# A change to a kernel

A Trainium2 kernel in raw Bass. Each change is traced through the code before it is run; then its result is given, and at the end why.

## The inputs

From the reference program:

~~~python
D_MODEL = 1024
BATCH = 1
SEQ = 512
DEPTH = 1
HEAD_DIM = 64
A_HEADS = 6
A_BRANCHES = ((128, 1), (512, 4), (2048, 16))
B_HEADS = 4
B_KEY_DIM = 32
B_VAL_DIM = 64
B_GATE_RANK = 16
B_GATE_TAU = 16.0
B_CHUNK = 16
C_HEADS = 6
C_BLOCK = 256
C_TOPK = 3
C_QCHUNK = 16
REL_BUCKETS = 32
REL_MAX_DIST = 2048
D_FF = 4 * D_MODEL
EPS = 1e-6
NEG_INF = -1e30
A_WIDTH = A_HEADS * HEAD_DIM
B_QK = B_HEADS * B_KEY_DIM
B_WIDTH = B_HEADS * B_VAL_DIM
C_WIDTH = C_HEADS * HEAD_DIM
MIX_WIDTH = A_WIDTH + B_WIDTH + C_WIDTH
IN_SIZES = (A_WIDTH, A_WIDTH, A_WIDTH, B_QK, B_QK, B_WIDTH, B_WIDTH, B_GATE_RANK, C_WIDTH, C_WIDTH, C_WIDTH)
IN_WIDTH = sum(IN_SIZES)
DEPTH_2 = 2
GRID_W = 64
CTX_LEN = 256
MLA_HEADS = 8
QK_NOPE = 64
QK_ROPE = 32
V_HEAD = 64
Q_LORA = 384
KV_LORA = 256
AXIS_ROPE = QK_ROPE // 2
ROPE_BASE = 10000.0
Q_BLOCK = 128
FNET_GROUPS = 4
FNET_GROUP_W = 64
FNET_W = FNET_GROUPS * FNET_GROUP_W
HYENA_W = 256
HYENA_CONV = 3
FILTER_EMB = 33
FILTER_ORDER = 64
OFF_Q = 0
def setup_inputs(seed=0):
    out = dict(first_inputs(seed))
    for name, value in second_inputs(seed + 1).items():
        if name != "x":
            out[name + "_2"] = value
    return out
def setup_inputs(seed=0):
    import zlib
    import numpy as np
    out = dict(_drawn_inputs(seed))
    spreads = {}
    factors = {'norm1_w': 3.53,
     'gla_b_a': 3.81,
     'gla_norm_w': 8.0,
     'norm2_w': 3.112,
     'final_norm_w': 2.7,
     'ctx_2': 4.752,
     'norm1_g_2': 3.416,
     'q_norm_g_2': 8.0,
     'kv_norm_g_2': 8.0,
     'hy_conv_b_2': 8.0,
     'hy_b1_2': 7.602,
     'hy_freq_2': 8.0,
     'hy_b2_2': 5.654,
     'norm2_g_2': 4.334}
    for name, (base, spread) in spreads.items():
        noise = np.random.default_rng([zlib.crc32(name.encode()), seed]).standard_normal(out[name].shape)
        drawn = base * np.exp(spread * noise) if base else spread * noise
        out[name] = __import__('jax').numpy.asarray(drawn.astype(out[name].dtype))
    for name, factor in factors.items():
        out[name] = (out[name] * factor).astype(out[name].dtype)
    return out
~~~

## The kernel

This version passes the check below. Parts that the changes do not touch are left out, as marked.

~~~python
import math
from contextlib import ExitStack
import numpy as np
import concourse.bass as bass
from concourse import mybir
F32 = mybir.dt.float32
F32R = mybir.dt.float32r
ALU = mybir.AluOpType
ACT = mybir.ActivationFunctionType
AX = mybir.AxisListType
P = 128
D = 1024
KT = D // P
S = 512
SC = 256
T2 = S + SC
DH = 64
EPS = 1e-6
A_HEADS = 6
B_HEADS, B_DK, B_DV, B_RANK, B_CHUNK, B_TAU = 4, 32, 64, 16, 16, 16.0
C_HEADS = 6
NCHUNK = S // B_CHUNK
REL_BUCKETS, REL_MAX = 32, 2048
# ... lines 24 to 26 left out
NOPE, ROPE = 64, 32
QL, KVL = 384, 256
HY = 256
SLOT = 1024
RING = 5
SPLIT_RING = 4
AHEAD = 2
GROUP = 4
NGROUP = 32 // GROUP
# ... lines 36 to 65 left out
    which = j // 16 * 8 + j % 8
    c["rope"] = np.tile(np.cos(ang)[:, which].T, (P // ROPE, 1))
# ... lines 68 to 75 left out
CONSTS = ["ident", "row", "spread", "mean64", "in_chunk", "not_first", "bucket_of", "log_reach", "rope", "rope_sin", "sign", "dft64"]
CONST_W = {"ident": P, "row": 11, "spread": P, "mean64": P, "in_chunk": P // B_CHUNK, "not_first": S,
# ... lines 78 to 92 left out
        step = 4 if L == S else 2
# ... lines 94 to 104 left out
        lo, hi = math.log(1e-2) / 1.5, math.log(1e-2) / 0.3
# ... lines 106 to 114 left out
    flat, at = [], {}
    for k, rows in out.items():
        at[k] = (len(flat), len(rows), rows[0].shape[1])
# ... lines 118 to 122 left out
def vec_plan():
    plan, at = {}, 0
# ... lines 125 to 129 left out
        at += n
# ... lines 131 to 137 stand in the diff
        self.sems, self.counts, self.at = {}, {}, {}
    def sem(self, name):
# ... lines 140 to 142 left out
    def did(self, name, key):
        name, part = PART_OF.get(name, (name, None))
        key = key if part is None else (part, key)
        assert (name, key) not in self.at, (name, key)
        self.counts[name] = self.counts.get(name, 0) + 1
        self.at[name, key] = self.counts[name]
        return self.sem(name), 1
    def when(self, name, key):
        name, part = PART_OF.get(name, (name, None))
        key = key if part is None else (part, key)
        return self.sem(name), (self.known[name, key] if self.known else 1)
class Dmas:
    def __init__(self, sem):
        self.sem, self.total = sem, 0
    def did(self):
        self.total += 16
        return self.sem, 16
def build(nc, dr, out_t, plan, known):
    with ExitStack() as top:
        led = Ledger(nc, top, known)
        did, when = led.did, led.when
# ... lines 164 to 171 left out
        WS = keep("weight_split", [P, SPLIT_RING, 2, SLOT], F32R)
        squares_at = free_at[0]
        SQ = keep("squares", [P, 2, T2])
        SQF = keep("shifted", [P, T2])
        X = keep("residual", [P, KT, T2])
        C = {n: keep("c_" + n, [P, CONST_W[n]]) for n in CONSTS if n not in ("bucket_of", "log_reach", "rope_sin")}
        vecs = keep("vecs", [P, VECS])
        MOD = keep("modulation", [P, 2, 2, 48])
        GS = keep("gain_scale", [P, 2, 2, 2, KT])
        gain_12 = keep("gain_of_both_norms", [P, KT])
        rs = keep("row_stats", [P, 1])
        norms = keep("filter_norms", [P, 2, 2])
        small = {name: keep("s_" + name, [P, cols]) for name, cols in (
            ("rel_bias", A_HEADS + C_HEADS), ("w_a2", P), ("fw1", 128), ("fw2", 128), ("fw3", 1024))}
        small_rows = {"rel_bias": REL_BUCKETS, "w_a2": B_RANK, "fw1": 33, "fw2": 64, "fw3": 64}
        arena = free_at[0] + 127 & ~127
        def place(name, shape, offset, dtype=F32):
            assert arena + offset + 4 * int(np.prod(shape[1:])) <= nc.sbuf_usable_end, name
            return nc.alloc_sbuf_tensor_at(name, shape, dtype, offset=arena + offset)
# ... lines 191 to 217 left out
        act_tmp_1 = place("hidden_tmp_1", [P, 2, S], 65536)
        squares_2 = place("squares_with_gain", [P, 2, S], 69632)
# ... lines 220 to 222 left out
        LAT = place("latents", [P, 5, T2], 0)
        KR = place("k_rope", [P, T2], 15360)
# ... lines 225 to 232 stand in the diff
        FE = place("fourier_even", [P, 512], 59424)
        FA = place("fourier_mid", [P, T2 // P, 512], 61472)
        VH = place("v_heads", [P, 2, MH * 2 * DH], 73760, F32R)
        OC = place("spectrum_odd", [P, 2, 512], 18432)
# ... lines 237 to 255 left out
        psum = top.enter_context(nc.psum_tensor("psum", [P, 8, 512], F32))
        X1, XB = [(0, S)], [(0, S), (S, T2)]
# ... lines 258 to 262 left out
        def vec(name, i=0, rows=P):
            return vecs[0:rows, VEC[name][0] + i:VEC[name][0] + i + 1]
        def bank(b, w=512, n=1):
            if n == 1:
                return psum[:, b, 0:w]
            return psum[:, b:b + 2, :].rearrange("p b w -> p (b w)")[:, 0:w]
# ... lines 269 to 275 left out
        bank_of = {}
        loads, load_at, split_at, split_use, done_with, next_split = [], {}, {}, {}, {}, {}
        inputs_first, inputs_rest, inputs_strips = (Dmas(led.sem("inputs_" + n)) for n in ("first", "rest", "strips"))
        inputs_context, inputs_late = Dmas(led.sem("inputs_context")), Dmas(led.sem("inputs_late"))
# ... lines 280 to 295 left out
        def lo_of(j):
            return "split_lo_pool" if j % 3 == 2 else "split_lo_vec"
        FINAL = 3 * P
        def sum_rows(nt, c):
            return FU[0:nt, 0, 0:P] if c == FINAL else SQ[0:nt, 1, c:c + P]
# ... lines 301 to 357 left out
        def mix_1_lo(t):
            return "mix1_pool" if OUT_ORDER.index(t) % 2 else "mix1_vec", ("lo", t)
# ... lines 360 to 417 left out
        IN2 = [(9, "conv", 2), (11, "conv", 4), (10, "conv", 3), (12, "conv", 5), (13, "rope", 0), (0, "latent", 0), (1, "latent", 1),
               (2, "latent", 2), (3, "latent", 3), (4, "latent", 4), (5, "fourier", 0), (6, "fourier", 1), (7, "conv", 0), (8, "conv", 1)]
        def two_on(name, m):
            return load_at[name(m + AHEAD)] if m + AHEAD < KT else load_at[name(m)] + AHEAD
        def in2_span(l, i):
            _, kind, j = IN2[i]
            return XB if kind == "rope" or kind == "latent" and j > 2 else ranges_of(l)
# ... lines 425 to 443 left out
        def tensor_program(pe):
# ... lines 445 to 447 left out
            def take(n=1, pool=None):
                kind = pool or ("pair" if n == 2 else "one")
                banks = pools.get(kind) or ([0, 2, 4, 6] if n == 2 else list(range(8)))
                b = banks[next_bank[kind] % len(banks)]
                next_bank[kind] += 1
                if pool is None:
                    next_bank["one" if n == 2 else "pair"] = (b + n) % 8 if n == 2 else (b // 2 + 1) % 4
                return b
            def wait_bank(*banks):
                for b in banks:
                    for name, key in freed.pop(b, ()):
                        pe.wait_ge(*when(name, key))
            def use_load(name, index, width=SLOT, split=False):
                i = len(loads)
                load_at[name, index] = i
                if split:
                    split_at[i] = len(split_use)
                    split_use[split_at[i]] = None
                loads.append((name, index, width, split))
                return i
            def keep_busy(n):
                b = take()
# ... lines 470 to 477 stand in the diff
                    for n, (squares, name, key) in enumerate(planes):
                        if n and idle:
                            keep_busy(idle)
                        pe.wait_ge(*when(name, key))
                        for t in range(nt):
                            m = pe.matmul(psum[0:nt, b, c:c + P], C["row"][:, 5 - t:5 - t + nt], squares[:, t * P:(t + 1) * P],
                                          start=n + t == 0, stop=n == len(planes) - 1 and t == nt - 1)
                m.then_inc(*did(tag + "_pe", "sums"))
                freed[b] = [freed_by]
            def sums_and_last(tag, sums, last, lo, hi, c=0):
                return (hi - lo) // P, c, [(sums[:, lo:hi], tag + "_vec", ("sum", KT - 2)), (last[:, lo:hi], tag + "_act", ("square", KT - 1))]
            def on_all_partitions(tag, nt, what="spread", c=0, r0=0, n=None, b=None):
                if b is None:
                    b = take(n or 2)
                    wait_bank(*range(b, b + (n or 2)))
                bank_of[tag, what] = b
                pe.wait_ge(*when(tag + "_vec", ("inverse", c)))
                for t in range(nt):
                    m = pe.matmul(psum[:, b + r0 + t // 4, t % 4 * P:(t % 4 + 1) * P], C["ident"][0:nt, t:t + 1].broadcast_to([nt, P]), sum_rows(nt, c),
                                  start=True, stop=True)
                    if t % 4 == 3 or t == nt - 1:
                        m.then_inc(*did(tag + "_pe", (what, r0 + t // 4)))
                return b
# ... lines 501 to 540 left out
            def product(tag, tiles, x, ranges, x_ready, evac, pool=None, order=range(KT)):
# ... lines 542 to 550 left out
                for k in range(KT):
                    for (i, _), b, load in zip(tiles, bs, at):
                        j = split_at[load]
                        w = WS[:, j % SPLIT_RING, :, order[k] * P:(order[k] + 1) * P]
                        if k == 0:
                            pe.wait_ge(*when(lo_of(j), j))
# ... lines 557 to 563 stand in the diff
                            split_use[j] = (tag, i)
                            for r in range(len(ranges)):
# ... lines 566 to 778 left out
            def mixers():
# ... lines 780 to 820 left out
                for _ in out:
                    pass
# ... lines 823 to 828 stand in the diff
                                sums_at, spread_at = (1, 4) if len(ranges) > 1 else (2, 6)
                                pair_in_parts(tag + "_up", [(f, w1(f)) for f in fs], HS, norm_tag, up_evac, sums_at, spread_at)
# ... lines 831 to 834 left out
                    elif g > 0:
                        for m in range(0, KT, 2):
                            j = split_at[use_load(*w2(g - 1, m // 2), split=True)]
                            pe.wait_ge(*when(lo_of(j), j))
# ... lines 839 to 845 stand in the diff
                                        pe.wait_ge(*when(tag + "_vec", ("lo", f, last_up(ranges, f))))
                                    w = WS[:, j % SPLIT_RING, :, (i * GROUP + jj) * P:(i * GROUP + jj + 1) * P]
# ... lines 848 to 880 left out
            def block_1():
# ... lines 882 to 884 left out
                for i in range(2, PARTED):
# ... lines 886 to 900 stand in the diff
                for lo, hi, nm in streams_of(l):
                    L, tag = hi - lo, f"filt{l}{nm}"
                    nt = L // P
# ... lines 904 to 944 left out
            def in_projection_2(l, norm_tag):
# ... lines 946 to 949 left out
                next(filt)
# ... lines 951 to 958 stand in the diff
                        bank_of[tag, i] = b
                    at = [use_load(*w, split=True) for _, w in pair]
                    steps = product_as_made(tag, pair, HS_2, X1, lambda k: part_ready(norm_tag + "a", k), evac, bs, at)
# ... lines 962 to 966 left out
                for i in range(2, 14):
                    if l and i == 4:
# ... lines 969 to 975 stand in the diff
                    if i == 10:
                        b = on_all_partitions(f"qn{l}", hi_all // P)
# ... lines 978 to 982 left out
            def mid(l):
# ... lines 984 to 1086 left out
                def back(lo, hi, nm):
                    L = hi - lo
# ... lines 1089 to 1219 left out
                    yield from product_as_made(out, tiles, HS_T2, halves_of(l), lambda i: ((f"mix2_{l}_act", ("hi", i)), mix2_lo(l, i)),
                                               lambda m, r: (out + "_vec", ("add", m, last_piece(halves_of(l), r))), bs, at, MIX2)
# ... lines 1222 to 1259 left out
        def vector_program(ve):
# ... lines 1261 to 1273 left out
            def square_sum(tag, n, buf, tmp, a, z):
                if n == 0 or n == KT - 1 and tag in LAST_APART:
                    return
                ve.wait_ge(*when(tag + "_act", ("square", n)))
                if n > 1:
                    ve.wait_ge(*when(tag + "_vec", ("sum", n - 1)))
                ve.tensor_tensor(buf[:, 0, a:z], buf[:, 0, a:z], tmp[:, a:z], ALU.add).then_inc(*did(tag + "_vec", ("sum", n)))
# ... lines 1281 to 1287 left out
                ve.tensor_tensor(SQ[:, 0, a:z], SQ[:, 0, a:z], SQ[:, 1, a:z], ALU.add).then_inc(*did(square_tag(norm, n, p) + "_vec", ("sum", n)))
# ... lines 1289 to 1295 left out
            def inverse(tag, nt, c=0):
                x = sum_rows(nt, c)
                ve.wait_ge(*when(tag + "_act", ("root", c)))
                ve.reciprocal(x, x).then_inc(*did(tag + "_vec", ("inverse", c)))
# ... lines 1300 to 1306 stand in the diff
                            ve.wait_ge(*when(tag + "_pe", (what, r)))
# ... lines 1308 to 1313 left out
                for t in range(KT):
                    if t + 1 < KT:
                        scaled(t + 1)
                    if t % 2:
                        yield
# ... lines 1319 to 1325 stand in the diff
                            ve.scalar_tensor_tensor(out=lo, in0=tmp, scalar=shift(t, r), in1=hi.bitcast(F32), op0=ALU.add,
                                                    op1=ALU.subtract).then_inc(*did(tag + "_vec", ("lo", t, r)))
# ... lines 1328 to 1333 left out
                        ve.scalar_tensor_tensor(out=x[:, a:z], in0=x[:, a:z], scalar=gain(t), in1=bank(bank_of[tag, "spread"] + r, z - a),
                                                op0=ALU.mult, op1=ALU.mult).then_inc(*did(tag + "_vec", ("scaled", t, r)))
# ... lines 1336 to 1347 left out
            def modulation():
                yield
                for n in range(48):
                    yield
                    ve.wait_ge(mod_sem[n % 4], 16 * (n // 4 + 1))
                    if n == 0:
                        ve.wait_ge(mod_cond, 32)
                    for v in range(2):
                        if n + v:
                            ve.wait_ge(*when("mod_vec", ("dot", n - 1, 1) if v == 0 else ("dot", n, 0)))
                        ve.tensor_tensor_reduce(out=mod_scratch[:, :], in0=mod_ring[:, n % 4, :], in1=cond[:, v, :], scale=1.0, scalar=0.0, op0=ALU.mult,
                                                op1=ALU.add, accum_out=MOD[:, 0, v, n:n + 1]).then_inc(*did("mod_vec", ("dot", n, v)))
                b0 = VEC["bmod_0"][0]
                ve.wait_ge(*when("mod_vec", ("dot", 47, 1)))
                for v in range(2):
                    ve.tensor_tensor(MOD[:, 0, v, :], MOD[:, 0, v, :], vecs[:, b0:b0 + 48], ALU.add).then_inc(*did("mod_vec", ("bias", v)))
                    ve.wait_ge(*when("mod_vec", ("bias", v)))
                    for w in range(2):
                        gains(0, v, w)
# ... lines 1367 to 1632 left out
                                ve.tensor_tensor(x, ps, x, ALU.add).then_inc(*did(tag + "_vec", ("add", m, p)))
# ... lines 1634 to 1637 left out
            def mlp(tag, w1, w2, HS, G, act_tmp, ranges, gate, work, sums, gained=None, next_norm=None):
                hi = ranges[-1][1]
                for g in range(NGROUP + 1):
# ... lines 1641 to 1658 left out
                    elif g > 0:
                        for m in range(0, KT, 2):
                            stage(*w2(g - 1, m // 2))
                            for i in range(2):
                                for p, (r, a, z, c) in enumerate(pieces_of(ranges)):
# ... lines 1664 to 1667 left out
                                    x, ps = X[:, m + i, a:z], psum[:, bank_of[tag, "down", g - 1, m + i] + r, c:c + z - a]
                                    if gate is None:
                                        ve.tensor_tensor(x, ps, x, ALU.add).then_inc(*did(tag + "_vec", ("down", g - 1, m + i, p)))
# ... lines 1671 to 1680 stand in the diff
            def add_down(tag, m, p, norm, gate):
                g, (_, a, z) = NGROUP - 1, parts_of(norm)[p]
# ... lines 1683 to 1687 left out
            def second_down(gate, gain, shift):
# ... lines 1689 to 1701 left out
                split_lo(last + 3)
# ... lines 1703 to 1723 stand in the diff
                mixers()
                out_projection("out1", lambda m: ("w_out1", m), X1, "n2", None, HS_T1, lambda t, r: vec("norm2", t), None)
                mlp("mlp1", lambda f: ("w_ff1", f), lambda g, m: ("w_ff2", (g, m)), HS_T1, G1, act_tmp_1, X1, None, beside_mlp(), "n3", "n3g")
                between_blocks()
            def filters(l):
                yield
                saved = 0
                for si, (lo, hi, nm) in enumerate(streams_of(l)):
                    L, tag = hi - lo, f"filt{l}{nm}"
                    nt = L // P
                    def sine(which, dst, ps, bias_name):
                        d, n_ = dst[0:64, 0:L], fturns[0:64, 0:L]
                        ve.tensor_scalar(d, ps, vec(bias_name, 0, 64), vec(f"ffr_{l}", 0, 64), ALU.add, ALU.mult).then_inc(*did(tag + "_vec", ("sine", which)))
                        magic = 1.5 * 2 ** 23
                        ve.wait_ge(*when(tag + "_vec", ("sine", which)))
                        ve.tensor_scalar(n_, d, 1.0 / (2 * math.pi), magic, ALU.mult, ALU.add).then_inc(*did(tag + "_vec", ("turns", which)))
                        ve.wait_ge(*when(tag + "_vec", ("turns", which)))
                        ve.tensor_scalar(n_, n_, magic, None, ALU.subtract).then_inc(*did(tag + "_vec", ("whole", which)))
# ... lines 1742 to 1748 left out
                            ve.scalar_tensor_tensor(out=d, in0=n_, scalar=-c, in1=d, op0=ALU.mult, op1=ALU.add).then_inc(*did(tag + "_vec", ("less", which, i)))
                        ve.wait_ge(*when(tag + "_vec", ("less", which, 2)))
                        ve.tensor_scalar(d, d, 3.1415925, -3.1415925, ALU.min, ALU.max).then_inc(*did(tag + "_vec", ("angle", which)))
# ... lines 1752 to 1780 left out
                                ve.tensor_tensor(fh1[:, :], fh1[:, :], fraw[:, j, :], ALU.add).then_inc(*did(tag + "_vec", ("abs", t)))
# ... lines 1782 to 1785 left out
            def in_projection_2(l):
# ... lines 1787 to 1793 left out
                def conv(i, j):
                    for r, (a, z) in enumerate(RG):
                        ps = psum[:, bank_of[tag, i] + r, 0:z - a]
# ... lines 1797 to 1804 left out
                    ve.tensor_tensor(U[:, 2 + i, 0:hi_all], U[:, 2 + i, 0:hi_all], U[:, 4 + i, 0:hi_all], ALU.mult).then_inc(*did(tag + "_vec", ("z", i)))
                def rope_key(i):
                    a, z = XB[0]
                    ps = psum[:, bank_of[tag, i], 0:z - a]
# ... lines 1809 to 1815 stand in the diff
                                            op1=ALU.mult).then_inc(*did(tag + "_vec", "rope_swapped_cos"))
                    ve.wait_ge(k_sin_sem, 16 * (l + 1))
                    ve.tensor_tensor(SQ[96:128, 0, 0:S], ps[64:96], k_sin[64:96, :], ALU.mult).then_inc(*did(tag + "_vec", "rope_sin"))
                    ve.scalar_tensor_tensor(out=SQ[64:96, 1, 0:S], in0=ps[96:128], scalar=minus, in1=k_sin[96:128, :], op0=ALU.mult,
                                            op1=ALU.mult).then_inc(*did(tag + "_vec", "rope"))
                    ve.wait_ge(*when(tag + "_vec", "rope"))
                    ve.tensor_tensor(KR[64:128, a:z], SQ[64:128, 0, 0:S], SQ[64:128, 1, 0:S], ALU.add).then_inc(*did(tag + "_vec", "rope_key"))
                def evac(i):
# ... lines 1824 to 1834 left out
                            ve.tensor_copy(dst[:, j, a:z], psum[:, bank_of[tag, i] + r, 0:z - a]).then_inc(*did(tag + "_vec", ("keep", i, r)))
# ... lines 1836 to 1840 left out
                if l == 0:
# ... lines 1842 to 1850 stand in the diff
                    stage("w_in2", (l, IN2[i][0]))
# ... lines 1852 to 1868 left out
            def mid(l):
# ... lines 1870 to 1876 left out
                    ve.tensor_tensor(FA[:, t, :], ps, up, ALU.add).then_inc(*did(tag + "_vec", ("plus", t)))
                    ve.wait_ge(*when(tag + "_vec", ("plus", t)))
                    ve.tensor_tensor(up, ps, up, ALU.subtract).then_inc(*did(tag + "_vec", ("less", t)))
# ... lines 1880 to 1903 left out
                        ve.tensor_copy(IN[1][:, t, 0:HY], IN[0][:, t, 0:HY]).then_inc(*did(tag + "_vec", ("z_in", nm, t)))
# ... lines 1905 to 1913 left out
                    ve.tensor_tensor(x[:, 0, :], ps, odd, ALU.add).then_inc(*did(tag + "_vec", ("plus_odd", nm, f, cs)))
                    a, b = (ps, odd) if cs == 0 else (odd, ps)
                    ve.tensor_tensor(x[:, 1, :], a, b, ALU.subtract).then_inc(*did(tag + "_vec", ("less_odd", nm, f, cs)))
# ... lines 1917 to 1925 left out
                        ve.tensor_tensor(rr, re[:, :, 0:HY], re[:, :, HY:512], ALU.mult).then_inc(*did(tag + "_vec", ("y_rr", nm, f)))
                        combine(nm, f, 1)
                        ve.wait_ge(*when(tag + "_vec", ("less_odd", nm, f, 1)))
                        ve.tensor_tensor(ii, im[:, :, 0:HY], im[:, :, HY:512], ALU.mult).then_inc(*did(tag + "_vec", ("y_ii", nm, f)))
# ... lines 1930 to 1947 left out
                def back(si, lo, hi, nm):
                    L = hi - lo
# ... lines 1950 to 2069 left out
            def block_2(l):
                RG = ranges_of(l)
# ... lines 2072 to 2078 stand in the diff
                mid(l)
                attention_2(l)
# ... lines 2081 to 2091 left out
        def scalar_program(ac):
# ... lines 2093 to 2106 left out
            def fetch(dst, src, group):
                ac.dma_start(dst, src).then_inc(*group.did())
            def square(tag, n, src, dsts, a, z, gain=1.0):
                dst = dsts[0] if n == 0 else dsts[1 + n % (len(dsts) - 1)]
                if n > len(dsts) - 1:
                    ac.wait_ge(*when(tag + "_vec", ("sum", n - len(dsts) + 1)))
                ac.activation(dst[:, a:z], src[:, a:z], ACT.Square, scale=gain).then_inc(*did(tag + "_act", ("square", n)))
# ... lines 2114 to 2129 left out
            def root_table(n):
                ac.activation(rs[:, 0:1], vec("eps"), ACT.Sqrt).then_inc(*did("table_act", n))
# ... lines 2132 to 2141 stand in the diff
                            continue
                        ac.activation(hi, tmp, ACT.Identity, bias=shift(t, r), scale=1.0).then_inc(*did(tag + "_act", ("hi", t, r)))
                        if t % 2:
                            if t > 1:
                                ac.wait_ge(*when(tag + "_pool", ("lo", t - 2, r)))
                            ac.activation(SQF[:, a:z], tmp, ACT.Identity, bias=shift(t, r), scale=1.0).then_inc(*did(tag + "_act", ("whole", t, r)))
                    yield
# ... lines 2149 to 2352 left out
            def mlp(tag, w1, w2, G, act_tmp, ranges, work, sums, gained=None, next_norm=None):
                hi = ranges[-1][1]
                for g in range(NGROUP + 1):
# ... lines 2356 to 2383 left out
                    elif g > 0:
                        for m in range(0, KT, 2):
                            stage(*w2(g - 1, m // 2))
# ... lines 2387 to 2393 stand in the diff
                for _ in work:
                    pass
            def down_squares(tag, m, p, norm):
                ac.wait_ge(*when(tag + "_vec", ("down", NGROUP - 1, m, ("part", p))))
                square_part(norm, m, p)
            def second_down(shift):
# ... lines 2400 to 2412 left out
                split_hi(last + 3)
# ... lines 2414 to 2439 stand in the diff
            def filters(l):
                yield
                for si, (lo, hi, nm) in enumerate(streams_of(l)):
                    L, tag = hi - lo, f"filt{l}{nm}"
                    nt = L // P
# ... lines 2445 to 2637 left out
            def block_2(l):
                RG = ranges_of(l)
                shift = lambda t, r: MOD[:, l, r, t:t + 1]
# ... lines 2641 to 2647 stand in the diff
                tag = f"l{l}n2"
                out_projection(f"out2_{l}", lambda m: ("w_out2", (l, m)), halves_of(l), tag, HS_T2, lambda t, r: MOD[:, l, r, 24 + t:25 + t])
# ... lines 2650 to 2655 left out
        def gpsimd_program(po):
            at = [0]
            def split_lo(upto):
                while at[0] <= upto and at[0] < len(loads):
# ... lines 2660 to 2666 left out
                    po.tensor_tensor(WS[:, k, 1, 0:w], ring_of(i, 0, w), WS[:, k, 0, 0:w].bitcast(F32), ALU.subtract).then_inc(*did("split_lo_pool", j))
# ... lines 2668 to 2678 stand in the diff
            def out_projection(name, norm, HS, shift):
# ... lines 2680 to 2769 left out
            def split_mix(l):
                hi = ranges_of(l)[-1][1]
                for i in range(KT):
                    name, key = mix2_lo(l, i)
# ... lines 2774 to 2780 stand in the diff
                            for f in fs:
                                stage(*w1(f))
                            for f in fs:
                                for p, (a, z) in enumerate(up_spans(ranges, f)):
# ... lines 2785 to 2795 stand in the diff
                    tag = f"filt{l}{nm}"
# ... lines 2797 to 2845 left out
            def attention_2(l):
# ... lines 2847 to 2857 left out
                if l == 0:
                    po.memset(QH[96:128, :, S:T2], 0.0).then_inc(*did(tag + "_pool", "no_turn"))
                    for h in range(MH):
# ... lines 2861 to 2865 left out
                        po.tensor_copy(QH[64:96, h % 3, S:T2], q_turn[m:m + 32, S:T2]).then_inc(*did(tag + "_pool", ("q_context", h)))
                po.wait_ge(*when(tag + "_pool", ("q_context", MH - 1) if l == 0 else ("k_rope", 2)))
# ... lines 2868 to 2881 stand in the diff
                    po.wait_ge(*when("l1n1a_pool", ("lo", KT - 1, 0)))
                po.dma_start(k_sin[64:128, :], dr["c_rope_sin"][64:128, :]).then_inc(k_sin_sem, 16)
# ... lines 2884 to 3058 left out
~~~

## The check

Each version is built for the chip and then run in the instruction-level simulator with its race detector on. The run must end, and the outputs must be finite and agree with the reference within bounds. A version can fail by a data race, a semaphore race, a deadlock, NaN or inf, wrong values, a read of memory that it has not written, or a refusal by the build. The simulator fills memory that was never written with NaN and refuses most reads of bytes that still belong to an earlier tile.

## Change 1, to the kernel above

~~~diff
--- before.py
+++ after.py
@@ -131,7 +131,8 @@
     return plan, at
 VEC, VECS = vec_plan()
 PART_OF = {f"{norm}{part}_{engine}": (f"{norm}_{engine}", part)
-           for norm in ("n2", "l0n2", "l1n1", "l1n2") for part in "ab" for engine in ("pe", "vec", "act", "pool")}
+           for norm, parts in (("n2", "ab"), ("l0n2", "ab"), ("l1n1", "ab"), ("l1n2", "ab"), ("n3", "c"))
+           for part in parts for engine in ("pe", "vec", "act", "pool")}
 class Ledger:
     def __init__(self, nc, stack, known):
         self.nc, self.stack, self.known = nc, stack, known
@@ -225,8 +226,11 @@
         FU = place("fourier_in", [P, 2, T2], 18432)
         U = place("conv_out", [P, 6, T2], 24576)
         HS_2 = place("normed_in", [P, 2, KT, T2], 43008, F32R)
+        HS_2X = place("normed_in_x", [P, 2, KT, S], 43008, F32R)
+        HS_2C = place("normed_in_context", [P, 2, KT, T2 - S], 75776, F32R)
         fh1, fh2, fturns = (place("filter_" + n, [P, S], 92192 + 2048 * i) for i, n in enumerate(("h1", "h2", "turns")))
         fraw = place("filter_raw", [P, 2, 512], 98336)
+        final_rows = place("final_rows", [P, S], 98336)
         fboth = place("filter_pair", [P, 2, 2, HY], 102432)
         H2 = place("mix_2", [P, KT, T2], 86240)
         IN = [place("spectrum_in_" + n, [P, S // P, 512], 43040 + 8192 * i) for i, n in enumerate(("cos", "sin"))]
@@ -470,8 +474,12 @@
                 wait_bank(b)
                 for _ in range(n):
                     pe.matmul(psum[0:32, b, 0:P], C["ident"][:, 0:32], C["ident"][:, :], start=True, stop=True)
-            def token_sums(tag, parts, freed_by, idle=4):
-                b = take()
+            def moving(x, part, k, lo, hi):
+                if x is not None:
+                    return x[:, part, k, lo:hi]
+                return HS_2X[:, part, k, lo:hi] if hi <= S else HS_2C[:, part, k, lo - S:hi - S]
+            def token_sums(tag, parts, freed_by, idle=4, b=None):
+                b = take() if b is None else b
                 bank_of[tag, "sums"] = b
                 wait_bank(b)
                 for nt, c, planes in parts:
@@ -557,7 +565,7 @@
                             wait_bank(*range(b, b + len(ranges)))
                         for part_w, part_x in ((0, 0), (0, 1), (1, 0)):
                             for r, (lo, hi) in enumerate(ranges):
-                                m = pe.matmul(psum[:, b + r, 0:hi - lo], w[:, part_w, :], x[:, part_x, k, lo:hi],
+                                m = pe.matmul(psum[:, b + r, 0:hi - lo], w[:, part_w, :], moving(x, part_x, k, lo, hi),
                                               start=k == 0 and part_w + part_x == 0, stop=k == KT - 1 and part_w == 1)
                         if k == KT - 1:
                             m.then_inc(*did("gemm", (tag, i)))
@@ -823,6 +831,12 @@
             def mlp(tag, w1, w2, HS, G, ranges, norm_tag, next_norm=None):
                 up_evac = lambda f, r: (tag + "_act", ("relu", f, min(r, last_up(ranges, f))))
                 for g in range(NGROUP + 1):
+                    if tag == "mlp1" and g == 5:
+                        token_sums("n3c", [(2, 0, [(SQ[:, 0, S:T2], "n3c_vec", ("sum", KT - 1))])], ("n3c_vec", "mean"), b=1)
+                    if tag == "mlp1" and g == 6:
+                        wait_bank(3)
+                        on_all_partitions("n3c", 2, "both", 2 * P, b=3)
+                        freed[3] = [("n3c_vec", ("scaled", KT - 1, 0))]
                     if g < NGROUP:
                         for fs in ([(0, 1), (2,), (3,)] if g == 0 else [(g * GROUP + j,) for j in range(GROUP)]):
                             if fs == (0, 1):
@@ -839,7 +853,7 @@
                             for i in range(2):
                                 b = take(2)
                                 bank_of[tag, "down", g - 1, m + i] = b
-                                wait_bank(b, b + 1)
+                                wait_bank(*range(b, b + len(ranges)))
                                 for jj in range(GROUP):
                                     f = (g - 1) * GROUP + jj
                                     if m + i == 0:
@@ -886,15 +900,6 @@
                     product("out1", [(i, ("w_out1", i))], HS_T1, X1, None, lambda i, r: ("out1_vec", ("add", i, r)))
                 out_and_norm("out1", [(i, ("w_out1", i)) for i in range(PARTED, KT)], HS_T1, "n2")
                 mlp("mlp1", lambda f: ("w_ff1", f), lambda g, m: ("w_ff2", (g, m)), HS_T1, G1, X1, "n2")
-                token_sums("n3", [(2, 2 * P, [(SQ[:, 0, S:T2], "n3c_vec", ("sum", KT - 1))]), sums_and_last("n3", SQ[:, 0, :], SQ[:, 1, :], 0, S),
-                                  sums_and_last("n3g", squares_2[:, 0, :], squares_2[:, 1, :], 0, S, P)], ("n3_vec", "mean"))
-                keep_busy(8)
-                b = on_all_partitions("n3", 4, "both", P)
-                on_all_partitions("n3", 2, "both", 2 * P, 1, b=b)
-                freed[b] = freed[b + 1] = [("n3_vec", ("scaled", 7, 1))]
-                b = on_all_partitions("n3", 4, "final", FINAL, n=1)
-                freed[b] = [("n3_vec", "first_block_done")]
-                keep_busy(6)
             def filters(l):
                 yield
                 pe.wait_ge(inputs_late.sem, LATE)
@@ -951,8 +956,34 @@
                 evac = lambda i, r: in2_evac(l, i, r)
                 pair = [(i, ("w_in2", (l, IN2[i][0]))) for i in range(2)]
                 if l == 0:
-                    x_ready = lambda k: ((norm_tag + "_act", ("hi", k, 1)), (norm_tag + ("_pool" if k % 2 else "_vec"), ("lo", k, 1)))
-                    product(tag, pair, HS_2, in2_span(l, 0), x_ready, evac)
+                    bs = [take(2) for _ in pair]
+                    for (i, _), b in zip(pair, bs):
+                        bank_of[tag, i] = b
+                    at = [use_load(*w, split=True) for _, w in pair]
+                    def context_product(n):
+                        j, b = split_at[at[n]], bs[n] + 1
+                        pe.wait_ge(*when(lo_of(j), j))
+                        wait_bank(b)
+                        for k in range(KT):
+                            for part_w, part_x in ((0, 0), (0, 1), (1, 0)):
+                                pe.matmul(psum[:, b, 0:T2 - S], WS[:, j % SPLIT_RING, part_w, k * P:(k + 1) * P], HS_2C[:, part_x, k, :],
+                                          start=k == 0 and part_w + part_x == 0, stop=k == KT - 1 and part_w == 1)
+                    pe.wait_ge(*when("n3c_act", ("hi", KT - 1, 0)))
+                    pe.wait_ge(*when("n3c_vec", ("lo", KT - 2, 0)))
+                    pe.wait_ge(*when("n3c_pool", ("lo", KT - 1, 0)))
+                    context_product(0)
+                    token_sums("n3", [(4, 0, [(SQ[:, 0, 0:S], "n3_vec", ("sum", KT - 2)), (SQF[:, 0:S], "n3_act", ("square", KT - 1))]),
+                                      sums_and_last("n3g", squares_2[:, 0, :], squares_2[:, 1, :], 0, S, P)], ("n3_vec", "gained"), 0)
+                    context_product(1)
+                    b = on_all_partitions("n3", 4, "both", P, n=1)
+                    freed[b] = [("n3_vec", ("scaled", KT - 1, 0))]
+                    x_ready = lambda k: ((norm_tag + "_act", ("hi", k, 0)), (norm_tag + ("_pool" if k % 2 else "_vec"), ("lo", k, 0)))
+                    steps = product_as_made(tag, pair, HS_2X, X1, x_ready, evac, bs, at, places=[(0, 0)])
+                    for step, _ in enumerate(steps):
+                        if step == 4:
+                            b = on_all_partitions("n3", 4, "final", FINAL, n=1)
+                            freed[b] = [("n3_act", "final")]
+                            next_bank["pair"] = (bs[1] // 2 + 1) % 4
                 else:
                     bs = [take(2) for _ in pair]
                     for (i, _), b in zip(pair, bs):
@@ -969,7 +1000,7 @@
                         for k in range(KT - 2, KT):
                             for name, key in part_ready(norm_tag + "b", k):
                                 pe.wait_ge(*when(name, key))
-                    product(tag, [(i, ("w_in2", (l, IN2[i][0])))], HS_2, in2_span(l, i), None, evac)
+                    product(tag, [(i, ("w_in2", (l, IN2[i][0])))], HS_2 if l else None, in2_span(l, i), None, evac)
                     next(filt, None)
                     if i == 8:
                         token_sums(f"qn{l}", [(hi_all // P, 0, [(SQ[:, 0, 0:hi_all], f"qn{l}_vec", ("sum", 2))])], (f"qn{l}_act", ("root", 0)))
@@ -1300,7 +1331,7 @@
             def normed_split(tag, HS, ranges, gain, shift, what="spread"):
                 for _ in normed_steps(tag, HS, ranges, gain, shift, what):
                     pass
-            def normed_steps(tag, HS, ranges, gain, shift, what="spread"):
+            def normed_steps(tag, HS, ranges, gain, shift, what="spread", at=0):
                 def scaled(t):
                     for r, (a, z) in enumerate(ranges):
                         if t == 0:
@@ -1319,7 +1350,7 @@
                         continue
                     for r, (a, z) in enumerate(ranges):
                         ve.wait_ge(*when(tag + "_act", ("hi", t, r)))
-                        tmp, hi, lo = SQ[:, t % 2, a:z], HS[:, 0, t, a:z], HS[:, 1, t, a:z]
+                        tmp, hi, lo = SQ[:, t % 2, a:z], HS[:, 0, t, a - at:z - at], HS[:, 1, t, a - at:z - at]
                         if shift is None:
                             ve.tensor_tensor(lo, tmp, hi.bitcast(F32), ALU.subtract).then_inc(*did(tag + "_vec", ("lo", t, r)))
                         else:
@@ -1671,10 +1702,12 @@
                                     else:
                                         ve.scalar_tensor_tensor(out=x, in0=ps, scalar=gate(m + i, a), in1=x, op0=ALU.mult,
                                                                 op1=ALU.add).then_inc(*did(tag + "_vec", ("down", g - 1, m + i, p)))
-                                if g == NGROUP:
+                                if g == NGROUP and not gained:
                                     square_sum(sums, m + i, SQ, SQ[:, 1, :], 0, hi)
-                                    if gained:
-                                        square_sum(gained, m + i, squares_2, squares_2[:, 1, :], 0, hi)
+                                elif g == NGROUP and m + i:
+                                    n = m + i - 1
+                                    square_sum(gained, n, squares_2, squares_2[:, 1, :], 0, hi)
+                                    square_sum(sums, n, SQ, SQF if n % 2 else SQ[:, 1, :], 0, hi)
                             next(work, None)
                 for _ in work:
                     pass
@@ -1703,21 +1736,23 @@
                 for _ in normed_part(norm, 1, HS_2, gain, shift):
                     pass
             def beside_mlp():
-                yield from modulation()
-                for _ in range(3):
+                for n, _ in enumerate(modulation()):
+                    if 16 <= n < 16 + KT:
+                        square_sum("n3c", n - 16, SQ, SQ[:, 1, :], S, T2)
+                    if n == 37:
+                        ve.wait_ge(*when("n3c_pe", "sums"))
+                        ve.tensor_scalar(sum_rows(2, 2 * P), psum[0:2, bank_of["n3c", "sums"], 0:P], D * EPS, None, ALU.add).then_inc(*did("n3c_vec", "mean"))
+                    if n == 40:
+                        inverse("n3c", 2, 2 * P)
                     yield
-                for t in range(KT):
-                    square_sum("n3c", t, SQ, SQ[:, 1, :], S, T2)
-                    yield
+                yield from normed_steps("n3c", HS_2C, [(S, T2)], lambda t, _: GS[:, 0, 0, 1, t:t + 1], lambda t, _: MOD[:, 0, 1, t:t + 1], "both", S)
             def between_blocks():
                 ve.wait_ge(*when("n3_pe", "sums"))
                 ps = psum[:, bank_of["n3", "sums"], :]
                 ve.tensor_scalar(sum_rows(4, FINAL), ps[0:4, 0:P], D * EPS, None, ALU.add).then_inc(*did("n3_vec", "sums"))
                 ve.wait_ge(*when("n3_vec", "sums"))
                 ve.scalar_tensor_tensor(out=sum_rows(4, P), in0=sum_rows(4, FINAL), scalar=EPS, in1=ps[0:4, P:2 * P], op0=ALU.mult, op1=ALU.add).then_inc(*did("n3_vec", "gained"))
-                ve.tensor_scalar(sum_rows(2, 2 * P), ps[0:2, 2 * P:3 * P], D * EPS, None, ALU.add).then_inc(*did("n3_vec", "mean"))
                 inverse("n3", 4, P)
-                inverse("n3", 2, 2 * P)
                 inverse("n3", 4, FINAL)
                 ve.tensor_tensor(gain_12[:, :], vecs[:, VEC["final1"][0]:VEC["final1"][0] + KT], GS[:, 0, 0, 0, :], ALU.mult).then_inc(*did("n3_vec", "gain"))
             def block_1():
@@ -1809,7 +1844,7 @@
                     ve.wait_ge(*when("gemm", (tag, i)))
                     ve.wait_ge(inputs_rest.sem, REST)
                     ve.wait_ge(inputs_late.sem, LATE)
-                    ve.wait_ge(*(when("n3_pool", ("lo", 7, 1)) if l == 0 else when("l1n1a_pool", ("lo", 7, 0))))
+                    ve.wait_ge(*(when("n3_pool", ("lo", 7, 0)) if l == 0 else when("l1n1a_pool", ("lo", 7, 0))))
                     cos, minus, plus = C["rope"], C["sign"][96:128, 0:1], C["sign"][96:128, 1:2]
                     ve.tensor_tensor(SQ[64:96, 0, 0:S], ps[64:96], cos[64:96, :], ALU.mult).then_inc(*did(tag + "_vec", "rope_cos"))
                     ve.scalar_tensor_tensor(out=SQ[96:128, 1, 0:S], in0=ps[96:128], scalar=plus, in1=cos[96:128, :], op0=ALU.mult,
@@ -1842,9 +1877,9 @@
                     split_lo(load_at["w_in2", (l, IN2[1][0])] + 2)
                     for t in range(KT):
                         if t == 0:
-                            ve.wait_ge(*when("n3_pe", ("final", 0)))
-                            ve.wait_ge(*when("n3_vec", ("scaled", 7, 1)))
-                        m = ve.scalar_tensor_tensor(out=X[:, t, 0:S], in0=X[:, t, 0:S], scalar=vec("final1", t), in1=bank(bank_of["n3", "final"]),
+                            ve.wait_ge(*when("n3_act", "final"))
+                            ve.wait_ge(*when("n3_vec", ("scaled", 7, 0)))
+                        m = ve.scalar_tensor_tensor(out=X[:, t, 0:S], in0=X[:, t, 0:S], scalar=vec("final1", t), in1=final_rows[:, :],
                                                     op0=ALU.mult, op1=ALU.mult)
                     m.then_inc(*did("n3_vec", "first_block_done"))
                 for i in range(2, 14):
@@ -2072,7 +2107,7 @@
                 shift = lambda t, r: MOD[:, l, r, t:t + 1]
                 if l == 0:
                     ve.wait_ge(*when("n3_vec", "gain"))
-                    normed_split("n3", HS_2, XB, lambda t, r: gain_12[:, t:t + 1] if r == 0 else GS[:, 0, 0, 1, t:t + 1], shift, "both")
+                    normed_split("n3", HS_2X, X1, lambda t, r: gain_12[:, t:t + 1], shift, "both")
                 else:
                     second_down(lambda m, a: MOD[:, 0, 0 if a < S else 1, 40 + m:41 + m], lambda t, r: GS[:, 1, 0, r, t:t + 1], shift)
                 in_projection_2(l)
@@ -2132,10 +2167,10 @@
             def normed_split(tag, HS, ranges, shift):
                 for _ in normed_steps(tag, HS, ranges, shift):
                     pass
-            def normed_steps(tag, HS, ranges, shift):
+            def normed_steps(tag, HS, ranges, shift, at=0):
                 for t in range(KT):
                     for r, (a, z) in enumerate(ranges):
-                        tmp, hi = SQ[:, t % 2, a:z], HS[:, 0, t, a:z]
+                        tmp, hi = SQ[:, t % 2, a:z], HS[:, 0, t, a - at:z - at]
                         ac.wait_ge(*when(tag + "_vec", ("scaled", t, r)))
                         if shift is None:
                             ac.copy(hi, tmp).then_inc(*did(tag + "_act", ("hi", t, r)))
@@ -2387,7 +2422,7 @@
                             if g == NGROUP:
                                 for i in range(2):
                                     ac.wait_ge(*when(tag + "_vec", ("down", g - 1, m + i, last_piece(ranges, len(ranges) - 1))))
-                                    square(sums, m + i, X[:, m + i, :], [SQ[:, 0, :], SQ[:, 1, :]], 0, hi)
+                                    square(sums, m + i, X[:, m + i, :], [SQ[:, 0, :], SQ[:, 1, :]] + ([SQF] if gained else []), 0, hi)
                                     if gained:
                                         square(gained, m + i, X[:, m + i, :], [squares_2[:, 0, :], squares_2[:, 1, :]], 0, hi, vec("final1", m + i))
                             next(work, None)
@@ -2414,26 +2449,30 @@
                 for _ in normed_part(norm, 1, HS_2, shift):
                     pass
             def beside_mlp():
-                for _ in range(1 + 48):
+                for n in range(1 + 48):
+                    if n == 8:
+                        for t in (KT - 2, KT - 1):
+                            ac.wait_ge(*when(*mix_1_lo(t)))
+                        for name in ("fw1", "fw3"):
+                            fetch(small[name][0:small_rows[name], :], dr[name], inputs_late)
+                        for name in ("rope", "dft64"):
+                            fetch(C[name][:, :], dr["c_" + name], inputs_late)
+                        fetch(X[:, :, S:T2], dr["ctx_t"], inputs_context)
+                    if n == 16:
+                        ac.wait_ge(inputs_context.sem, 16)
+                    if 16 <= n < 16 + KT:
+                        square("n3c", n - 16, X[:, n - 16, :], [SQ[:, 0, :], SQ[:, 1, :]], S, T2)
+                    if n == 38:
+                        x = sum_rows(2, 2 * P)
+                        ac.wait_ge(*when("n3c_vec", "mean"))
+                        ac.activation(x, x, ACT.Sqrt, scale=1.0 / D).then_inc(*did("n3c_act", ("root", 2 * P)))
                     yield
-                for t in (KT - 2, KT - 1):
-                    ac.wait_ge(*when(*mix_1_lo(t)))
-                for name in ("fw1", "fw3"):
-                    fetch(small[name][0:small_rows[name], :], dr[name], inputs_late)
-                for n in ("rope", "dft64"):
-                    fetch(C[n][:, :], dr["c_" + n], inputs_late)
-                fetch(X[:, :, S:T2], dr["ctx_t"], inputs_context)
-                for _ in range(3):
-                    yield
-                ac.wait_ge(inputs_context.sem, 16)
-                for t in range(KT):
-                    square("n3c", t, X[:, t, :], [SQ[:, 0, :], SQ[:, 1, :]], S, T2)
-                    yield
+                yield from normed_steps("n3c", HS_2C, [(S, T2)], lambda t, _: MOD[:, 0, 1, t:t + 1], S)
             def block_1():
                 mixers()
                 out_projection("out1", lambda m: ("w_out1", m), X1, "n2", HS_T1, None)
                 mlp("mlp1", lambda f: ("w_ff1", f), lambda g, m: ("w_ff2", (g, m)), G1, act_tmp_1, X1, beside_mlp(), "n3", "n3g")
-                for nt, c, step in ((4, P, "gained"), (2, 2 * P, "mean"), (4, FINAL, "sums")):
+                for nt, c, step in ((4, P, "gained"), (4, FINAL, "sums")):
                     x = sum_rows(nt, c)
                     ac.wait_ge(*when("n3_vec", step))
                     ac.activation(x, x, ACT.Sqrt, scale=1.0 / D).then_inc(*did("n3_act", ("root", c)))
@@ -2641,7 +2680,9 @@
                 if l == 1:
                     second_down(shift)
                 else:
-                    normed_split("n3", HS_2, XB, shift)
+                    normed_split("n3", HS_2X, X1, shift)
+                    ac.wait_ge(*when("n3_pe", ("final", 0)))
+                    ac.copy(final_rows[:, :], bank(bank_of["n3", "final"])).then_inc(*did("n3_act", "final"))
                 in_projection_2(l)
                 mid(l)
                 attention_2(l)
@@ -2668,11 +2709,16 @@
             def stage(name, index):
                 split_lo(load_at[name, index] + AHEAD)
             def normed_split(tag, HS, ranges, shift):
-                for t in range(1, KT, 2):
-                    for r, (a, z) in enumerate(ranges):
+                for _ in normed_steps(tag, HS, ranges, shift):
+                    pass
+            def normed_steps(tag, HS, ranges, shift, at=0):
+                for t in range(KT):
+                    for r, (a, z) in enumerate(ranges if t % 2 else ()):
                         po.wait_ge(*when(tag + "_act", ("hi" if shift is None else "whole", t, r)))
                         whole = SQ[:, 1, a:z] if shift is None else SQF[:, a:z]
-                        po.tensor_tensor(HS[:, 1, t, a:z], whole, HS[:, 0, t, a:z].bitcast(F32), ALU.subtract).then_inc(*did(tag + "_pool", ("lo", t, r)))
+                        po.tensor_tensor(HS[:, 1, t, a - at:z - at], whole, HS[:, 0, t, a - at:z - at].bitcast(F32),
+                                         ALU.subtract).then_inc(*did(tag + "_pool", ("lo", t, r)))
+                    yield
             def normed_part(norm, p, HS, shift):
                 tag, a, z = parts_of(norm)[p]
                 normed_split(tag, HS, [(a, z)], shift)
@@ -2774,7 +2820,7 @@
                     if name.endswith("_pool"):
                         po.wait_ge(*when(f"mix2_{l}_act", ("hi", i)))
                         po.tensor_tensor(mix2_part(1, i, hi), H2[:, MIX2[i], 0:hi], mix2_part(0, i, hi).bitcast(F32), ALU.subtract).then_inc(*did(name, key))
-            def mlp(tag, w1, w2, act_tmp, ranges, next_norm=None):
+            def mlp(tag, w1, w2, act_tmp, ranges, next_norm=None, work=iter(())):
                 for g in range(NGROUP + 1):
                     if g < NGROUP:
                         for fs in ([(0, 1), (2,), (3,)] if g == 0 else [(g * GROUP + j,) for j in range(GROUP)]):
@@ -2785,11 +2831,18 @@
                                     x = act_tmp[:, f % 2, a:z]
                                     po.wait_ge(*when(tag + "_act", ("hi", f, p)))
                                     po.tensor_tensor(x, x, x, ALU.mult).then_inc(*did(tag + "_pool", ("square", f, p)))
+                            for f in fs:
+                                next(work, None)
                     if g == NGROUP and next_norm:
                         split_lo(load_at[w2(g - 1, KT // 2 - 1)])
                     elif g > 0:
                         for m in range(0, KT, 2):
                             stage(*w2(g - 1, m // 2))
+                            next(work, None)
+            def beside_mlp():
+                for _ in range(1 + 48):
+                    yield
+                yield from normed_steps("n3c", HS_2C, [(S, T2)], 1, S)
             def filters(l):
                 yield
                 for si, (lo, hi, nm) in enumerate(streams_of(l)):
@@ -2868,14 +2921,14 @@
             def block_1():
                 mixers()
                 out_projection(lambda m: ("w_out1", m), "n2", HS_T1, None)
-                mlp("mlp1", lambda f: ("w_ff1", f), lambda g, m: ("w_ff2", (g, m)), act_tmp_1, X1)
+                mlp("mlp1", lambda f: ("w_ff1", f), lambda g, m: ("w_ff2", (g, m)), act_tmp_1, X1, work=beside_mlp())
             def block_2(l):
                 RG = ranges_of(l)
                 tag = f"l{l}n2"
                 last = load_at["w_in2", (l, IN2[0][0])] - 1
                 if l == 0:
-                    normed_split("n3", HS_2, XB, 1)
-                    po.wait_ge(*when("n3_pool", ("lo", KT - 1, 1)))
+                    normed_split("n3", HS_2X, X1, 1)
+                    po.wait_ge(*when("n3_pool", ("lo", KT - 1, 0)))
                 else:
                     split_lo(last + 2)
                     normed_part("l1n1", 0, HS_2, 1)
~~~

### Trace

1. Hunks in order:
- `PART_OF` gains `n3c`, sharing the `n3_*` semaphores.
- `HS_2X`, `HS_2C` and `final_rows` are placed.
- `moving` is added and `token_sums` accepts a bank.
- Products read through `moving`.
- PE's `mlp` sums context in bank 1 at g=5 and spreads in bank 3 at g=6. Down waits shrink to one bank for X1.
- The old n3 sums leave `block_1`. The first in-projection pair gets `context_product`, then the x part.
- Vector, ACT and Pool `normed_steps` gain `at`. The context norm moves into `beside_mlp`. The n3 squares alternate SQ plane 1 and SQF.
- The last row scale reads `final_rows`, filled by ACT. Pool's `mlp` takes `work`.

2. Do the new views tile the old buffer? `HS_2` covers 43008 + 2·8·768·4 = 92160. `HS_2X` is 2·8·512·4 = 32768 bytes, ending at 75776. `HS_2C` is 2·8·256·4 = 16384 bytes, ending at 92160. The filter buffers begin at 92192. `final_rows` is 98336 to 100384, inside `fraw`, so the arena does not grow. `moving` gives (0,512) to `HS_2X` and (512,768) to `HS_2C` minus 512. The split is exact.

3. Can the shared semaphores count wrongly? `did("n3c_vec", key)` becomes ("n3_vec", ("c", key)). Each name is incremented by one engine in trace order, and the part keeps keys unique: ("c", ("scaled",7,0)) against ("scaled",7,0). No duplicate assert follows.

4. Work slots on ACT, vector and Pool: the printed Pool code has 4 up and 4 down calls per group, thus 4 in g=0, 8 in g=1..7, 4 in g=8, total 64. Pool needs 49 + 8 = 57 yields, so its missing drain loop leaves nothing behind. Vector and ACT drain. Their up slots are partly left out; the same spacing is taken for them.

5. Does PE at g=5 wait on work that comes later? It waits `n3c_vec ("sum", 7)`, issued at n=23. Calls before g=5 reach n=35, so it is already issued. Vector n=37 (second call of g=5) waits `n3c_pe sums`, issued before g=5's ups. ACT n=38 waits `mean`; vector n=40 waits `root`. PE at g=6 waits `("inverse", 256)` from n=40. Vector and ACT reach `normed_steps` at call 49, after g=6 started at 44. The chain runs forward.

6. Could bank 3 stop PE? `freed[3]` holds `scaled 7`, which comes in g=7. Down takes pairs 0,2,4,6 and now waits only `range(b, b+1)`, so bank 3 is skipped. Up products come from `product`, whose take line is left out; its later `wait_bank(*range(b, b + len(ranges)))` fits a pair start too. If up drew single banks, PE could wait on bank 3 for vector work behind it. The printed lines do not show that.

7. SQ rows: the context mean writes SQ[0:2,1,256:384] while the context sums sit at 512:768. SQ plane 1 was last used by n2; PE waited for those splits in g=0, and vector waited for PE at n=37. ACT's g=8 squares overwrite 0:512 of plane 1; ACT has waited context `scaled`, which waited PE's `both`. The row read is finished by then.

8. Context norm handshakes: ACT writes `HS_2C` after vector's `scaled(t)`; Pool reads SQF[:,512:768] after `whole`; ACT's next odd whole waits `n3c_pool lo t-2`. Modulation has consumed every ring load before its tail, so any alias of the ring is dead on vector. GS for stream 1 is written by `gains` shortly before `scaled(0)` reads it as a pointer scalar. The Trainium skill's VectorE page says a DRAIN alone does not make that read safe. The body of `gains` and the tail after it are left out, so a missing completion wait cannot be established.

9. The fetch of X[:, :, S:T2] moves to n=8 with its waits on `mix_1_lo` 6 and 7 retained. ACT waits 16 on `inputs_context` at n=16, and vector reads after ACT's square, so the data has landed. The two `inputs_late` loops remain, so LATE keeps its total.

10. The n3 squares: ACT has dsts [SQ0, SQ1, SQF], thus n=1→SQF, 2→SQ1, 7→SQF. It waits sum n−2 for n>2: n=3 waits sum 1, the reader of SQF. Vector uses SQF for odd n, matching. At m+i=7 vector sums n=6 and leaves 7. PE reads SQ0 after sum 6 and SQF after square 7. ACT's gained square n waits n3g sum n−1, which vector performs after down n, already needed by ACT. No cycle.

11. First pair in block 2: PE waits hi 7, vector lo 6, Pool lo 7 of context. In-order semaphores cover the earlier tiles. Both weights are staged by the last w2 stage plus AHEAD=2. Banks are pairs b0 and b0+2; the next singles are b0+4 for sums, b0+5 for both, b0+6 for final. None meets the open pairs. The context matmuls carry no increment, but the later `gemm` increment covers them because matmuls complete in program order, as the Trainium skill's TensorE page states.

12. Reuse of bank b0+1: `product_as_made` is called with X1, and how it fills `freed` is left out. If it records only bank b0, i=3 would retake b0+1 guarded only by r=0's evacuation and by weight splits. Vector issues the splits and evacuations on one queue, which may order it as well. This is the riskiest PSUM reuse, not decidable from print.

13. Final rows: `inverse("n3", 4, FINAL)` precedes PE's step 4. ACT waits `("final",0)` before copying PSUM to SBUF, a legal ScalarE read. Vector waits `n3_act final` before its scaling. `fraw` is filled only after vector's filter chain, issued after that scaling. `freed[b]` names the ACT copy.

14. Weighing: slots, aliases, SQ rows and the handshakes are ordered. What remains is the GS read after `gains`, and reuse of the context bank. No printed line makes either fail. The riskiest new access is the context spread held in bank 3, closed by the down path's `wait_bank(*range(b, b + len(ranges)))`. The forecast is a pass, with a race as the main alternative.

Verdict before the run: it passes the check (chance of passing: 64 in 100).

### Result

The version failed with a data race.

~~~text
RaceCondition: Single-core race (core 0)
READ(gain_scale_65) without proper synchronization with prior op WRITE(gain_scale_65) which is DVE instruction #720, but this READ is only synchronized with DVE instructions through #719.
Prior Instruction I-14631 : DVE TensorScalarPtr wait:S[mod_vec]>=100 out=[dt.float32@gain_scale_65_set+8:[[64, 128], [1, 8]]] in=[dt.float32@modulation_64_set+56:[[192, 128], [1, 8]], 1, dt.float32@vecs_63_set+37:[[233, 128], [1, 8]]] op0=AluOpType.add reverse0=False op1=AluOpType.mult reverse1=False apply_transpose=False is_tensor_scalar_addr=False is_scalar_tensor_tensor=True is_tensor_tensor_scan=False negate_second_output=False  update:S[mod_vec]++1
Current Instruction I-14634 : DVE TensorScalarPtr wait:S[n3_pe]>=2 out=[dt.float32@squares_51_set+512:[[1536, 128], [1, 256]]] in=[dt.float32@residual_53_set+512:[[6144, 128], [1, 256]], dt.float32@gain_scale_65_set+8:[[64, 128], [1, 1]], dt.float32@psum_set+1536:[[4096, 128], [1, 256]]] op0=AluOpType.mult reverse0=False op1=AluOpType.mult reverse1=False apply_transpose=False is_tensor_scalar_addr=False is_scalar_tensor_tensor=True is_tensor_tensor_scan=False negate_second_output=False  update:S[n3_vec]++1
~~~

## Trying a fix

Step 8 names it. DVE #720, `gains(0, 1, 0)`, writes `gain_scale_65` at +8; `scaled(0)` (I-14634) reads it after waiting only `n3_pe>=2`. The earlier `mod_vec>=100` covers #719, the bias. The repair must wait for every `mod_vec` increment already issued, immediately before `normed_steps`.

~~~diff
--- before.py
+++ after.py
@@ -1746,4 +1746,5 @@
                         inverse("n3c", 2, 2 * P)
                     yield
+                ve.wait_ge(led.sem("mod_vec"), led.counts["mod_vec"])
                 yield from normed_steps("n3c", HS_2C, [(S, T2)], lambda t, _: GS[:, 0, 0, 1, t:t + 1], lambda t, _: MOD[:, 0, 1, t:t + 1], "both", S)
             def between_blocks():
~~~

The ledger has counted 96 dots, two biases and likely four gains, so the wait is for 102, past the 101 that the writer posts. All those increments precede it on the vector queue, so no deadlock arises, and no count or space changes. The risk is a second race that the first one hid: context bank reuse, or `HS_2C` and `final_rows` over block 1 buffers whose placement is left out. Chance of passing: 77 in 100.

The patched version passed the check.

The run confirms that the wait in front of `normed_steps` ends the report and that nothing else fails the check; the patched version was not run on a chip. It cures the fault and keeps the moved context norm. "The repair must wait for every `mod_vec` increment already issued" asks too much: count 101 covers the reported write. The message bears out the forecast's "likely four gains", hence 102: the reported gain waits for 100, which is 96 dots, two biases and one increment from each of the first two calls of `gains`.

## Why change 1 failed

Issue order on one engine does not show that an earlier write has completed; here the detector asks for a wait that covers a semaphore increment at or after the write. Before the change the read stood behind `ve.wait_ge(*when("n3_vec", "gain"))`, an increment of a later vector instruction.

Chip harm is unclear. The Trainium skill's VectorE page measured stale pointer scalars between consecutive operations and says that one intervening operation removes the staleness. The second gain likely stands between. The page still describes a semaphore as the compiler's requirement.

The trace in hindsight. Step 8 reached the exact pair: "GS for stream 1 is written by `gains` shortly before `scaled(0)` reads it as a pointer scalar". It even cited the page that calls this unsafe, then stopped at "a missing completion wait cannot be established". Step 14 listed the read as still open, found that no printed line made it fail, and forecast a pass.

The printed code leaned the other way. `modulation()` puts a wait before the consumer, as in `ve.wait_ge(*when("mod_vec", ("bias", v)))` ahead of `gains(0, v, w)`. The moved consumer brings none for the gains, and the PE wait that it does have rests on the inverse at n=40, before they are written. Step 14 also named bank 3 as the riskiest new access, although the hazard of step 8 had no closing line.

The bank reuse left open in step 12 stands unchanged in the patched version, and the simulator reported nothing there. That does not settle the chip.

To carry over. When a read, such as that of a per-partition scalar, moves to just after the instructions of its own engine that write the data, look for a completion wait that covers that write; a wait on another engine helps only if its chain starts from an increment at or after the write.
